# A change to a kernel

A Trainium2 kernel in raw Bass. Each change is traced through the code before it is run; then its result is given, and at the end why.

## The inputs

From the reference program:

~~~python
D_MODEL = 2048
BATCH = 1
SEQ = 256
DEPTH = 1
RMS_EPS = 1e-6
ROPE_THETA = 10000.0
MIX_WIDTH = D_MODEL
HG_WIDTH = MIX_WIDTH // 2
HG_DK = 128
HG_DV = 128
HG_HEADS = HG_WIDTH // HG_DV
HG_CHUNK = 64
NSA_WIDTH = MIX_WIDTH - HG_WIDTH
NSA_DH = 64
NSA_HEADS = NSA_WIDTH // NSA_DH
NSA_KV = 2
NSA_REP = NSA_HEADS // NSA_KV
CMP_LEN = 32
CMP_STRIDE = 16
CMP_HIDDEN = 256
SEL_LEN = 64
SEL_TOP = 16
WINDOW = 512
Q_BLOCK = 128
MEM_LEN = 256
X_HEADS = 4
X_DH = 128
D_FF = ((8 * D_MODEL // 3) + 255) // 256 * 256
IN_SIZES = (HG_HEADS * HG_DK, HG_HEADS * HG_DK, HG_WIDTH, HG_WIDTH,
            NSA_WIDTH,
            NSA_KV * NSA_DH, NSA_KV * NSA_DH,
            NSA_KV * NSA_DH, NSA_KV * NSA_DH,
            NSA_KV * NSA_DH, NSA_KV * NSA_DH,
            NSA_HEADS * 3)
D_IN = sum(IN_SIZES)
kernel_name = "hybrid_hgrn2_nsa_macaron_layer"
~~~

The reference program's inputs, by name, type and shape:

~~~text
x: float32 [1, 256, 2048]
mem: float32 [1, 256, 2048]
positions: int32 [1, 256]
ffn1_norm: float32 [1, 2048]
ffn1_w_gate: float32 [1, 2048, 5632]
ffn1_w_up: float32 [1, 2048, 5632]
ffn1_w_down: float32 [1, 5632, 2048]
mix_norm: float32 [1, 2048]
w_in: float32 [1, 2048, 5936]
hgrn_lb_logits: float32 [2, 1024]
hgrn_out_norm: float32 [1, 1024]
nsa_cmp_pe: float32 [1, 32, 64]
nsa_cmp_k_w1: float32 [1, 2048, 256]
nsa_cmp_k_w2: float32 [1, 256, 64]
nsa_cmp_v_w1: float32 [1, 2048, 256]
nsa_cmp_v_w2: float32 [1, 256, 64]
w_out: float32 [1, 2048, 2048]
xattn_norm: float32 [1, 2048]
mem_norm: float32 [1, 2048]
xattn_wq: float32 [1, 2048, 512]
xattn_wk: float32 [1, 2048, 512]
xattn_wv: float32 [1, 2048, 512]
xattn_wo: float32 [1, 512, 2048]
ffn2_norm: float32 [1, 2048]
ffn2_w_gate: float32 [1, 2048, 5632]
ffn2_w_up: float32 [1, 2048, 5632]
ffn2_w_down: float32 [1, 5632, 2048]
final_norm: float32 [2048]
~~~

## The kernel

This version passes the check below. Parts that the changes do not touch are left out, as marked.

~~~python
from contextlib import ExitStack
import concourse.bass as bass
from concourse import mybir
P = 128
F32 = mybir.dt.float32
F32R = mybir.dt.float32r
I32 = mybir.dt.int32
U8 = mybir.dt.uint8
ALU = mybir.AluOpType
ACT = mybir.ActivationFunctionType
AX_X = mybir.AxisListType.X
D = 2048
SEQ = 256
NT = SEQ // P
MEM = 256
EPS = 1e-6
D_FF = 5632
HG_HEADS, HG_D = 8, 128
HG_W = HG_HEADS * HG_D
NSA_HEADS, NSA_KV, DH = 16, 2, 64
REP = NSA_HEADS // NSA_KV
CMP_LEN, CMP_STRIDE, CMP_HIDDEN = 32, 16, 256
N_CMP = (SEQ - CMP_LEN) // CMP_STRIDE + 1
CPAD = 16
X_HEADS, X_DH = 4, 128
D_IN = 4 * HG_W + NSA_HEADS * DH + 6 * NSA_KV * DH + NSA_HEADS * 3
C_NSA = 4 * HG_W
C_KV = NSA_HEADS * DH
C_GATE = C_KV + 6 * NSA_KV * DH
W_NSA = C_GATE + NSA_HEADS * 3
W_Z = (W_NSA + 63) // 64 * 64
NEG = -1e30
TWO_PI = 6.283185307179586
PI_A = 6.28125
PI_B = 0.00193500518798828125
PI_C = TWO_PI - PI_A - PI_B
ROUND = 12582912.0
NW = 512
KT_U = 2
SLOTS = 4
KD = D // P
KF = D_FF // P
U_G = KD // KT_U
U_D = KF // KT_U
FF_CHUNKS = D_FF // NW
D_CHUNKS = D // NW
IN_GROUPS = ([(C_NSA + C_KV, NW), (C_NSA + C_KV + NW, D_IN - C_NSA - C_KV - NW),
# ... lines 48 to 51 left out
U_IN = U_DN1 + U_D * D_CHUNKS
CMP = -1
MID = ([(g, j) for g in range(5) for j in range(U_G)] + [(5, j) for j in range(6)]
       + [(CMP, j) for j in range(U_G)] + [(5, j) for j in range(6, U_G)]
       + [(g, j) for g in range(6, len(IN_GROUPS)) for j in range(U_G)])
OUT_ORDER = ([(n, j) for n in (0, 1) for j in (4, 5)] + [(n, j) for n in (0, 1) for j in (6, 7)]
             + [(n, j) for n in (2, 3) for j in (4, 5, 6, 7)])
OUT_NSA = len(OUT_ORDER)
OUT_COLS = (2, 3, 0, 1)
OUT_ORDER += [(n, j) for n in OUT_COLS for j in range(4)]
U_CMP = U_IN + MID.index((CMP, 0))
U_OUT = U_IN + len(MID)
FILL_ROPE, FILL_ROPED, FILL_Q, FILL_K, FILL_CMP = 1, 2, 2, 2, U_G
FILL_HID, FILL_KV, FILL_SC, FILL_PC = 2, 2, 2, 4
_LEFT = (len(MID) - 4 * U_G - 8 * FILL_ROPE - FILL_ROPED - FILL_Q - FILL_K - FILL_CMP - FILL_HID - FILL_KV - FILL_SC
         - FILL_PC)
SLOTS_U, SLOTS_ALL = 32, 36
ITEM_UNITS = [_LEFT * (i + 1) // SLOTS_U - _LEFT * i // SLOTS_U for i in range(SLOTS_U)]
HG_STEPS = 3 + 2 * 7
HG_FILL = (0, 1, 2, 4, 7, 10, 13, 16)
assert U_IN + 4 * U_G + 8 * FILL_ROPE + FILL_ROPED + FILL_Q + FILL_K == U_CMP
U_MEMK = U_OUT + U_G * D_CHUNKS
U_XQ = U_MEMK + U_G
U_MEMV = U_XQ + U_G
U_XO = U_MEMV + U_G
U_XOG = X_HEADS // KT_U
MEMT_AT = (7, 9, 13, 15)
U_GU2 = U_XO + U_XOG * D_CHUNKS
GATE2 = -2
XO_GATE = ((0, 0), (0, 1), (1, 0), (1, 1), (2, 0), (2, 1), (GATE2, 0), (GATE2, 1), (3, 0), (3, 1))
assert len(XO_GATE) == U_XOG * D_CHUNKS + 2
U_DN2 = U_GU2 + 2 * U_G * FF_CHUNKS
U_END = U_DN2 + U_D * D_CHUNKS
B_H1 = 0
B_MIXN = B_H1 + FF_CHUNKS
B_MIX = B_MIXN + 4
B_XAN = B_MIX + 2
B_KX = B_XAN + 4
# ... lines 90 to 92 left out
V_ROWS = 120
N_F1, N_MEM, N_MIX, N_XA, N_F2, N_FIN = range(6)
LEVELS = [1, 2, 4, 8, 16, 32, 64]
def layer_program(nc, a, c, out):
    with ExitStack() as ctx:
        def sem(name):
            return ctx.enter_context(nc.semaphore(name))
        arena = ctx.enter_context(nc.sbuf_tensor("arena", [P, 206 * 1024], U8))
        base = (nc.sbuf_base - 206 * 1024 + 63) // 64 * 64
        at = [base]
        def put(name, shape, dt, size=4):
            n = size
            for s in shape[1:]:
                n *= s
            t = nc.alloc_sbuf_tensor_at(name, shape, dt, offset=at[0])
            at[0] += (n + 31) // 32 * 32
            return t
# ... lines 110 to 151 left out
        def place(name, shape, off, dt=F32):
            n = 1 if dt == U8 else 4
            for s in shape[1:]:
                n *= s
            assert ff + off + n <= ff_end, name
            return nc.alloc_sbuf_tensor_at(name, shape, dt, offset=ff + off)
# ... lines 158 to 187 left out
        def place_xt(name, shape):
            n = 4
            for d in shape[1:]:
                n *= d
            t_ = nc.alloc_sbuf_tensor_at(name, shape, F32, offset=xt[0])
            xt[0] += n
            assert xt[0] <= xt_end, name
            return t_
        fT = place_xt("fT", [P, HG_HEADS, SEQ])
        qfT = place_xt("qfT", [P, HG_HEADS, SEQ])
        kgT = place_xt("kgT", [P, HG_HEADS, SEQ])
# ... lines 199 to 202 left out
        att = place("att", [P, HG_HEADS, NT, P], 0)
        att_x = place("att_x", [P, HG_HEADS, P], 8192)
        lvl_f32 = place("lvl_f32", [P, len(LEVELS), P // 2], 86016)
        lvl_mask = place("lvl_mask", [P, len(LEVELS), P // 2], 88064, U8)
# ... lines 207 to 213 left out
        OX = 40
        MEM_T = 28
        psum = ctx.enter_context(nc.psum_tensor("psum", [P, 8, 512], F32))
# ... lines 217 to 273 left out
        pc_ready = sem("pc_ready")
        pc_turned = sem("pc_turned")
        pcT_ready = sem("pcT_ready")
        gates_ready = sem("gates_ready")
        s_done = sem("s_done")
        s_taken = sem("s_taken")
        e_ready = sem("e_ready")
        p_ready = sem("p_ready")
        p_turned = sem("p_turned")
        pT_ready = sem("pT_ready")
        pv_done = sem("pv_done")
        o_hi = sem("o_hi")
        o_taken = sem("o_taken")
        x_part = sem("x_part")
        f_turned = sem("f_turned")
        f_sig = sem("f_sig")
        hq_turned = sem("hq_turned")
        hq_taken = sem("hq_taken")
        kf_ready = sem("kf_ready")
        dg_done = sem("dg_done")
        dg_taken = sem("dg_taken")
        qk_ready = sem("qk_ready")
        lv_done = sem("lv_done")
        lv_taken = sem("lv_taken")
        cross_done = sem("cross_done")
        cross_taken = sem("cross_taken")
        ho_done = sem("ho_done")
        ho_sq = sem("ho_sq")
        ho_gated = sem("ho_gated")
        ho_var = sem("ho_var")
        ho_std = sem("ho_std")
        g_silu = sem("g_silu")
        mix_ready = sem("mix_ready")
        qx_ready = sem("qx_ready")
        qx_turned = sem("qx_turned")
        qx_taken = sem("qx_taken")
        xs_done = sem("xs_done")
        xm_ready = sem("xm_ready")
        xe_ready = sem("xe_ready")
        xp_ready = sem("xp_ready")
        xp_turned = sem("xp_turned")
        xpT_ready = sem("xpT_ready")
        xo_done = sem("xo_done")
        xo_hi = sem("xo_hi")
        xo_lo = sem("xo_lo")
        fin_ready = sem("fin_ready")
        fin_sq = sem("fin_sq")
        fin_row = sem("fin_row")
        fn_loaded = sem("fn_loaded")
# ... lines 323 to 326 left out
        block = ctx.enter_context(nc.Block())
        def cols(w, j, c0, width):
            return w[KT_U * P * j:KT_U * P * (j + 1), c0:c0 + width].rearrange("(k p) n -> p k n", p=P)
        def dyn_cols(w, j, chunk):
            return w[KT_U * P * j:KT_U * P * (j + 1), bass.ts(chunk, NW)].rearrange("(k p) n -> p k n", p=P)
        @block.sync
        def _(sp):
            def load(u, slot, src, first=False):
                if not first:
                    sp.wait_ge(w_lo_ready, u - (SLOTS - 1))
                sp.dma_start(w_raw[:, slot, :, 0:src.shape[2]], src).then_inc(w_loaded[slot], 16)
            def load_mem(i):
                sp.dma_start(mem_x[i % 2][:], a["mem"][:, i * NW:(i + 1) * NW].rearrange("(t p) n -> p t n", p=P))\
                  .then_inc(mem_loaded[i % 2], 16)
            def load_memt(i):
                sp.dma_start(memt_raw[i % 2][:], a["memt"][4 * P * i:4 * P * (i + 1), :].rearrange("(k p) t -> p k t", p=P))\
                  .then_inc(memt_loaded[i % 2], 16)
            def load_xt(j):
                sp.dma_start(xt_raw[:, KT_U * j:KT_U * j + KT_U, :],
                             a["xt"][KT_U * P * j:KT_U * P * (j + 1), :].rearrange("(k p) t -> p k t", p=P))\
                  .then_inc(xt_loaded[j], 16)
            def gate_up(u0, wg, wu, k0):
                for k in range(k0, 2 * U_G):
                    w, j = (wg, wu)[k // U_G], k % U_G
                    u = u0 + k
                    if u < U_G:
                        load_xt(u)
                    load(u, u % SLOTS, cols(w, j, 0, NW), first=u < SLOTS)
                with sp.Fori(1, FF_CHUNKS) as ch:
                    for k, w in enumerate((wg, wu)):
                        for j in range(U_G):
                            kk = U_G * k + j
                            load(u0 + 2 * U_G * ch + kk, (u0 + kk) % SLOTS, dyn_cols(w, j, ch))
            def down(u0, w):
                for n in range(D_CHUNKS):
                    for j in range(U_D):
                        u = u0 + U_D * n + j
                        if u == U_DN1:
                            load_mem(0)
                            load_mem(1)
                        if u in (U_DN1 + 20, U_DN1 + 21):
                            sp.wait_ge(mem_sq, u - U_DN1 - 19)
                            load_mem(u - U_DN1 - 18)
                        load(u, u % SLOTS, cols(w, j, n * NW, NW))
# ... lines 371 to 373 left out
            for i, (g, j) in enumerate(MID):
                if i == 2 * U_G:
                    sp.wait_ge(z_ready, 1)
                    sp.dma_start(lvl_f32[:], c["lvl_mask"]).then_inc(mask_loaded, 16)
                src = cols(a["cw1"], j, 0, NW) if g == CMP else cols(a["w_in"], j, *IN_GROUPS[g])
                load(U_IN + i, (U_IN + i) % SLOTS, src)
# ... lines 380 to 400 left out
            for i, (c0, c1) in enumerate(((0, NW), (NW, D - NW))):
                sp.wait_ge(out_ready, i + 1)
                sp.dma_start(out[0:P, c0:c1], x[:, 0, c0:c1]).then_inc(stored, 16)
                sp.wait_ge(out_scaled, i + 1)
                sp.dma_start(out[P:SEQ, c0:c1], x[:, 1, c0:c1]).then_inc(stored, 16)
            for t in range(NT):
                sp.wait_ge(out_ready, t + 3)
# ... lines 408 to 410 left out
        def _(act):
            chain = [0]
            def link(ins):
                chain[0] += 1
                ins.then_inc(act_step, 1)
                act.wait_ge(act_step, chain[0])
            def split(u, slot, turn_no, first=False):
                act.wait_ge(w_loaded[slot], 16 * turn_no)
                if not first:
                    act.wait_ge(unit_done, u - (SLOTS - 1))
                nc.scalar.activation(w_hi[:, slot], w_raw[:, slot], ACT.Copy).then_inc(w_hi_ready, 1)
            def step(u):
                if u + SLOTS < U_END:
                    split(u + SLOTS, u % SLOTS, u // SLOTS + 2)
            mid = [0]
            def fill(n):
                for _ in range(n):
                    step(U_IN + mid[0])
                    mid[0] += 1
            def take(b, pos, dst, kt, scale=None, junk=None):
                act.wait_ge(turned, b + 1)
                if scale is None:
                    nc.scalar.activation(dst[:, kt:kt + 4, :] if isinstance(kt, int) else dst[:, bass.ts(kt[0], 4), :],
                                         turn[pos], ACT.Copy).then_inc(turn_hi, 1)
                    return
                for j in range(4):
                    last = nc.scalar.activation(dst[:, kt + j, :], turn[pos][:, j, :], ACT.Copy,
                                                scale=vec[:, scale + j:scale + j + 1])
                last.then_inc(turn_hi, 1)
            def squares(src, norm, n):
                for t in range(NT):
                    last = nc.scalar.activation(sg[:, t, :], src[:, t, n * NW:(n + 1) * NW], ACT.Square,
                                                accum_out=ss[:, norm, t, n:n + 1])
                last.then_inc(sq_done, 1)
                sq[0] += 1
                act.wait_ge(sq_done, sq[0])
            sq = [0]
            def root(norm):
                act.wait_ge(var_ready, norm + 1)
                nc.scalar.activation(std[:, norm, :], var[:, norm, :], ACT.Sqrt).then_inc(std_ready, 1)
            def load_x(n):
                act.dma_start(x[:, :, n * NW:(n + 1) * NW],
                              a["x"][:, n * NW:(n + 1) * NW].rearrange("(t p) n -> p t n", p=P))\
                   .then_inc(x_loaded[n], 16)
            def load_tables():
                act.dma_start(ident[:], c["ident"]).then_inc(ident_loaded, 16)
                act.dma_start(pos_i[:], a["pos"].rearrange("(t p) -> p t", p=P), allow_slow_non_contiguous=True)\
                   .then_inc(const_loaded, 16)
                for dst, name in ((inv_f, "inv_f"), (causal, "causal"), (cmp_add, "cmp_add"), (cmp_mul, "cmp_mul"),
                                  (diag_blk, "diag_blk")):
                    act.dma_start(dst[:], c[name]).then_inc(const_loaded, 16)
                for i, name in enumerate(("kw2", "vw2")):
                    act.dma_start(w2[:, i], a[name].rearrange("(k p) n -> p k n", p=P)).then_inc(const_loaded, 16)
            def split_cols(dst, kt, src, k0, scale, done, count=4):
                for j in range(count):
                    last = nc.scalar.activation(dst[:, kt + j, :], src[:, k0 + j, :], ACT.Copy,
                                                scale=vec[:, scale + j:scale + j + 1])
                last.then_inc(done, 1)
            def split_x(j):
                act.wait_ge(xt_loaded[j], 16)
                split_cols(xT_hi, KT_U * j, xt_raw, KT_U * j, V_F1 + KT_U * j, xs_hi, KT_U)
            def split_mem(n):
                act.wait_ge(memt_loaded[n % 2], 16 * (n // 2 + 1))
                split_cols(ffT_hi, MEM_T + 4 * n, memt_raw[n % 2], 0, V_MEM + 4 * n, memt_hi)
            def mem_squares(n):
                act.wait_ge(mem_loaded[n % 2], 16 * (n // 2 + 1))
                for t in range(NT):
                    last = nc.scalar.activation(sg[:, t, :], mem_x[n % 2][:, t, :], ACT.Square,
                                                accum_out=ss[:, N_MEM, t, n:n + 1])
                last.then_inc(mem_sq, 1)
                act.wait_ge(mem_sq, n + 1)
# ... lines 482 to 572 left out
            for b in range(2):
                act.wait_ge(q_turned, b + 1)
                nc.scalar.activation(qT[:, 4 * b:4 * b + 4, :], turn[b], ACT.Copy).then_inc(q_taken, 1)
            fill(FILL_Q)
            act.wait_ge(k_turned, 1)
            nc.scalar.activation(kT[:].rearrange("p b g s -> p (b g) s"), turn[0], ACT.Copy).then_inc(k_taken, 1)
            act.wait_ge(blk_ready, 1)
            nc.scalar.activation(blk_hi[:], blk[:], ACT.Copy).then_inc(blk_hi_ready, 1)
            fill(FILL_K)
            fill(FILL_CMP)
# ... lines 583 to 594 left out
            nc.scalar.activation(pcT[0:REP * N_CMP], psum[0:REP * N_CMP, 6, :].rearrange("p (t g s) -> p t g s", t=NT, g=2),
                                 ACT.Copy).then_inc(pcT_ready, 1)
            def width(i):
                return P if i < 8 else 2 * P
            def exps(i):
                t, h0 = i // 8, 2 * (i % 8)
                act.wait_ge(s_taken, i + 1)
                for hh in range(2):
                    for b in range(2):
                        w = width(i)
                        r = prob[i % 3][:, hh, b * w:(b + 1) * w]
                        last = nc.scalar.activation(r, r, ACT.Exp, scale=DH ** -0.5,
                                                    bias=mx[:, t, h0 + hh, b:b + 1],
                                                    accum_out=sm[:, t, h0 + hh, b:b + 1])
                last.then_inc(e_ready, 1)
            def takeT(m):
                act.wait_ge(p_turned, m + 1)
                if m >= 2:
                    act.wait_ge(pv_done, m - 1)
                w = 2 * width(m // 2)
                nc.scalar.activation(probT[:, m % 2, 0:w], psum[:, 6, 0:w], ACT.Copy).then_inc(pT_ready, 1)
            hg_at = [0]
            def recurrence_step():
                k = hg_at[0]
                hg_at[0] += 1
                if k == 0:
                    for b in range(2):
                        act.wait_ge(f_turned, b + 1)
                        nc.scalar.activation(fT[:, 4 * b:4 * b + 4, :], hturn[b], ACT.Sigmoid).then_inc(f_sig, 1)
                elif k == 1:
                    for b in range(2):
                        act.wait_ge(hq_turned, b + 1)
                        nc.scalar.activation(qfT[:, 4 * b:4 * b + 4, :], hturn[b], ACT.Copy).then_inc(hq_taken, 1)
                elif k == 2:
                    act.wait_ge(z_ready, len(IN_GROUPS))
                    for t in range(NT):
                        last = nc.scalar.activation(z_ig[:, t, HG_W:], z_ig[:, t, HG_W:], ACT.Silu)
                    last.then_inc(g_silu, 1)
            out_at = [0]
            def out_fill(n):
                for _ in range(n):
                    step(U_OUT + out_at[0])
                    out_at[0] += 1
            def slot(q):
                if q < SLOTS_U:
                    fill(ITEM_UNITS[q])
                else:
                    out_fill(1)
            def take_o(k):
                t, g = k // 2, k % 2
                act.wait_ge(pv_done, REP * (k + 1))
                nc.scalar.activation(nsa_hi[:, 4 * g:4 * g + 4, t * P:(t + 1) * P],
                                     psum[:, 7, :].rearrange("p (j s) -> p j s", s=P), ACT.Copy).then_inc(o_hi, 1)
            for i in range(18):
                slot(2 * i)
                if i >= 2:
                    takeT(2 * i - 4)
                if i >= 6 and i % 4 == 2:
                    take_o(i // 4 - 1)
                if i < 16:
                    exps(i)
                slot(2 * i + 1)
                if i >= 2:
# ... lines 658 to 664 left out
            nc.scalar.activation(att_x[:].rearrange("p h s -> p (h s)"),
                                 psum[:, 6:8, :].rearrange("p b n -> p (b n)"), ACT.Copy).then_inc(cross_taken, 1)
            out_fill(1)
            for t in range(NT):
# ... lines 669 to 698 left out
            for j in range(U_G):
                step(U_XQ + j)
                if j == 2:
                    act.wait_ge(turned, B_KX + 1)
                    nc.scalar.activation(kxT[:, 0:2, :], turn[0][:, 0:2, :], ACT.Copy).then_inc(turn_hi, 1)
            step(U_MEMV)
            step(U_MEMV + 1)
            act.wait_ge(qx_turned, 1)
            nc.scalar.activation(qxT[:], turn[0], ACT.Copy).then_inc(qx_taken, 1)
            step(U_MEMV + 2)
            for h in range(X_HEADS):
# ... lines 710 to 723 left out
            act.wait_ge(unit_done, U_MEMV + U_G)
            nc.scalar.activation(vx[:, 1, :], pair[0][:, 1, :], ACT.Copy, scale=rstd[:, N_MEM, 1:2]).then_inc(vx_ready, 1)
            step(U_MEMV + 7)
            for i in range(2):
# ... lines 728 to 751 left out
        def _(dve):
            chain = [0]
            def link(ins):
                chain[0] += 1
                ins.then_inc(dve_step, 1)
                dve.wait_ge(dve_step, chain[0])
            def split(u, slot):
                dve.wait_ge(w_hi_ready, u + 1)
                nc.vector.tensor_tensor(w_lo[:, slot], w_raw[:, slot], w_hi[:, slot].bitcast(F32), ALU.subtract)\
                  .then_inc(w_lo_ready, 1)
            def step(u):
                if u + SLOTS < U_END:
                    split(u + SLOTS, u % SLOTS)
            mid = [0]
            def fill(n):
                for _ in range(n):
                    g, j = MID[mid[0]]
                    u = U_IN + mid[0]
                    step(u)
                    mid[0] += 1
                    if g != CMP and j == U_G - 1:
                        c0, width = IN_GROUPS[g]
                        dst, d0 = ((z_n, c0 - C_NSA) if c0 >= C_NSA else
                                   (z_ig, c0 - 2 * HG_W) if c0 >= 2 * HG_W else (z_qf, c0))
                        dve.wait_ge(unit_done, u + 1)
                        for t in range(NT):
                            last = nc.vector.tensor_scalar(dst[:, t, d0:d0 + width], pair[g % 2][:, t, 0:width],
                                                           rstd[:, N_MIX, t:t + 1], None, ALU.mult)
                        last.then_inc(z_ready, 1)
# ... lines 781 to 793 left out
            def variance(norm, sq, done=None):
                dve.wait_ge(done or sq_done, sq)
                link(nc.vector.tensor_reduce(var[:, norm, :], ss[:, norm], AX_X, ALU.add))
                nc.vector.tensor_scalar(var[:, norm, :], var[:, norm, :], 1.0 / D, EPS, ALU.mult, ALU.add)\
                  .then_inc(var_ready, 1)
            def inverse(norm):
                dve.wait_ge(std_ready, norm + 1)
                nc.vector.reciprocal(rstd[:, norm, :], std[:, norm, :]).then_inc(rstd_ready, 1)
                dve.wait_ge(rstd_ready, norm + 1)
            def split_cols(lo, klo, src, k0, hi, khi, scale, done, count=4):
                for j in range(count):
                    last = nc.vector.scalar_tensor_tensor(
                        out=lo[:, klo + j, :], in0=src[:, k0 + j, :], scalar=vec[:, scale + j:scale + j + 1],
                        in1=hi[:, khi + j, :].bitcast(F32), op0=ALU.mult, op1=ALU.subtract)
                last.then_inc(done, 1)
            def split_x(j):
                dve.wait_ge(xs_hi, j + 1)
                k = KT_U * j
                split_cols(xT_lo, k, xt_raw, k, xT_hi, k, V_F1 + k, xs_lo, KT_U)
            def split_mem(n):
                dve.wait_ge(memt_hi, n + 1)
                split_cols(ffT_lo, MEM_T + 4 * n, memt_raw[n % 2], 0, ffT_hi, MEM_T + 4 * n, V_MEM + 4 * n, memt_lo)
            def lower_bound_args():
                l0, l1 = vec[:, V_LB:V_LB + 8], vec[:, V_LB + 8:V_LB + 16]
                link(nc.vector.tensor_tensor(lb_w[:, 4, :], l0, l1, ALU.max))
                nc.vector.tensor_tensor(lb_w[:, 0, :], l0, lb_w[:, 4, :], ALU.subtract)
                nc.vector.tensor_tensor(lb_w[:, 1, :], l1, lb_w[:, 4, :], ALU.subtract).then_inc(lb_exp, 1)
            def lower_bound():
                dve.wait_ge(lb_exp, 2)
                link(nc.vector.tensor_tensor(lb_w[:, 4, :], lb_w[:, 2, :], lb_w[:, 3, :], ALU.add))
                link(nc.vector.reciprocal(lb_w[:, 4, :], lb_w[:, 4, :]))
                link(nc.vector.tensor_tensor(lb_w[:, 0, :], lb_w[:, 2, :], lb_w[:, 4, :], ALU.mult))
                link(nc.vector.tensor_scalar(lb_w[:, 1, :], lb_w[:, 0, :], -1.0, 1.0, ALU.mult, ALU.add))
# ... lines 827 to 870 left out
            def residual(src, n, factor):
                for t in range(NT):
                    xc = x[:, t, n * NW:(n + 1) * NW]
                    last = nc.vector.scalar_tensor_tensor(out=xc, in0=src[:, t, :], scalar=factor, in1=xc,
                                                          op0=ALU.mult, op1=ALU.add)
                last.then_inc(x_ready, 1)
# ... lines 877 to 972 left out
            for t in range(NT):
# ... lines 974 to 981 left out
                link(nc.vector.tensor_reduce(cm, p3, AX_X, ALU.max))
                nc.vector.tensor_tensor(p3, p3, cm.unsqueeze(2).broadcast_to(sh), ALU.subtract).then_inc(sc_ready, 1)
            for t in range(NT):
                p3 = pc[:, t, :].rearrange("p (h n) -> p h n", n=N_CMP)
# ... lines 986 to 991 left out
                link(nc.vector.tensor_tensor(cs, cs, gate[:, t, :, 0], ALU.mult))
                nc.vector.tensor_tensor(p3, p3, cs.unsqueeze(2).broadcast_to(sh), ALU.mult).then_inc(pc_ready, 1)
            fill(FILL_PC)
            def maxima(i):
# ... lines 996 to 1022 left out
            def take_o(k):
                t, g = k // 2, k % 2
                dve.wait_ge(o_hi, k + 1)
                nc.vector.tensor_tensor(nsa_lo[g][:, :, t * P:(t + 1) * P],
                                        psum[:, 7, :].rearrange("p (j s) -> p j s", s=P),
                                        nsa_hi[:, 4 * g:4 * g + 4, t * P:(t + 1) * P].bitcast(F32),
                                        ALU.subtract).then_inc(o_taken, 1)
            out_at = [0]
            def out_fill(n):
                for _ in range(n):
                    i = out_at[0]
                    out_at[0] += 1
                    if i < OUT_NSA and OUT_ORDER[i] in ((0, 7), (1, 7)):
                        c = OUT_ORDER[i][0]
                        dve.wait_ge(unit_done, U_OUT + i + 1)
                        for t in range(NT):
                            xc = x[:, t, c * NW:(c + 1) * NW]
                            last = nc.vector.tensor_tensor(xc, pair[c][:, t, :], xc, ALU.add)
                        last.then_inc(x_part, 1)
                    step(U_OUT + i)
            hg_at = [0]
            def recurrence_step():
                k = hg_at[0]
                hg_at[0] += 1
                if k == 0:
                    return
                if k == 1:
                    dve.wait_ge(f_sig, 2)
# ... lines 1051 to 1053 left out
                    link(last)
                    nc.vector.tensor_scalar(kgT[:], fT[:], -1.0, 1.0, ALU.mult, ALU.add).then_inc(kf_ready, 1)
                    return
                if k == 2:
                    for b in range(4):
                        dve.wait_ge(dg_done, b + 1)
                        nc.vector.tensor_tensor(att[:, 2 * b:2 * b + 2].rearrange("p h t s -> p (h t) s"),
                                                psum[:, 4 + b, :].rearrange("p (c s) -> p c s", s=P),
                                                ident[:].unsqueeze(1).broadcast_to([P, 4, P]), ALU.mult)\
                          .then_inc(dg_taken, 1)
                    for half in range(2):
                        hs = slice(4 * half, 4 * half + 4)
                        nc.vector.tensor_tensor(qfT[:, hs], qfT[:, hs], fT[:, hs], ALU.mult).then_inc(qk_ready, 1)
                    dve.wait_ge(mask_loaded, 16)
                    link(nc.vector.tensor_copy(lvl_mask[:], lvl_f32[:]))
                    return
                n = k - 3
                l, half = n // 2, n % 2
                m = LEVELS[l]
                hs = slice(4 * half, 4 * half + 4)
                dve.wait_ge(qk_ready, n + 1)
                dve.wait_ge(lv_done, n + 1)
                q4 = qfT[:, hs].rearrange("p h (b x m) -> p (h b) x m", x=2, m=m)
                k4 = kgT[:, hs].rearrange("p h (b x m) -> p (h b) x m", x=2, m=m)
                t4 = tots[m][:, hs].rearrange("p h (b x) -> p (h b) x", x=2)
                nb = HG_HEADS // 2 * SEQ // (2 * m)
                if m < LEVELS[-1]:
                    nc.vector.tensor_tensor(tots[2 * m][:, hs].rearrange("p h b -> p (h b)"),
                                            t4[:, :, 0], t4[:, :, 1], ALU.mult)
                nc.vector.tensor_tensor(q4[:, :, 1, :], q4[:, :, 1, :],
                                        t4[:, :, 0].unsqueeze(2).broadcast_to([P, nb, m]), ALU.mult)
                nc.vector.tensor_tensor(k4[:, :, 0, :], k4[:, :, 0, :],
                                        t4[:, :, 1].unsqueeze(2).broadcast_to([P, nb, m]),
                                        ALU.mult).then_inc(qk_ready, 1)
                if l:
                    dve.wait_ge(lv_taken, n - 1)
                a5 = att[:, hs].rearrange("p h t (b x m) -> p (h t) b x m", x=2, m=m)
                m4 = lvl_mask[:, l, :].rearrange("p (b m) -> p b m", m=m).unsqueeze(1)
                nc.vector.copy_predicated(
                    a5[:, :, :, 1, :], m4.broadcast_to([P, 8, P // (2 * m), m]),
                    psum[:, 4 + n % 4, :].rearrange("p (c b m) -> p c b m", c=8, m=m)).then_inc(lv_taken, 1)
            def slot(q):
                if q < SLOTS_U:
                    fill(ITEM_UNITS[q])
                else:
                    out_fill(1)
            for i in range(18):
                if i < 16:
                    maxima(i)
                slot(2 * i)
                if i >= 6 and i % 4 == 2 and i < 18:
                    take_o(i // 4 - 1)
                if 1 <= i < 17:
                    weigh(i - 1)
                slot(2 * i + 1)
            take_o(3)
            for k in range(HG_STEPS):
                recurrence_step()
                if k - 1 in HG_FILL:
                    out_fill(1)
            out_fill(2)
            dve.wait_ge(g_silu, 1)
            for t in range(NT):
                dve.wait_ge(ho_sq, t + 1)
                link(nc.vector.tensor_reduce(hst[:, 0, t, :], fT[:, 4 * t:4 * t + 4, :].rearrange("p h (x d) -> p (h x) d", x=2),
# ... lines 1119 to 1123 left out
            for t in range(NT):
# ... lines 1125 to 1127 left out
                o3v = z_ig[:, t, HG_W:].rearrange("p (h d) -> p h d", d=HG_D)
                last = nc.vector.tensor_tensor(o3v, o3v, hst[:, 3, t, :].unsqueeze(2).broadcast_to([P, HG_HEADS, HG_D]),
                                               ALU.mult)
            last.then_inc(mix_ready, 1)
# ... lines 1132 to 1192 left out
            def residual_xo(n, u):
                dve.wait_ge(unit_done, u + 1)
                residual(pair[(n + 1) % 2], n, 1.0)
# ... lines 1196 to 1227 left out
        def _(pe):
            def unit(u, slot, hi, khi, lo, klo, dst, width, first, last):
                pe.wait_ge(w_lo_ready, u + 1)
                for kk in range(KT_U):
                    for t in range(NT):
                        ts = slice(t * P, (t + 1) * P)
                        passes = ((hi[:, khi + kk, ts], w_hi), (hi[:, khi + kk, ts], w_lo), (lo[:, klo + kk, ts], w_hi))
                        for n, (act_t, w) in enumerate(passes):
                            mm = nc.tensor.matmul(dst[:, t, 0:width], act_t, w[:, slot, kk, 0:width],
                                                  start=(first and kk == 0 and n == 0),
                                                  stop=(last and kk == KT_U - 1 and n == 2))
                mm.then_inc(unit_done, 1)
            def batch(b, pos, src, wait_taken=True):
                if wait_taken:
                    pe.wait_ge(turn_lo, b)
                for j in range(4):
                    for t in range(NT):
                        tr = nc.tensor.transpose(turn[pos][:, j, t * P:(t + 1) * P], src(j, t), ident[:])
                tr.then_inc(turned, 1)
            def x_tiles(n):
                return lambda j, t: x[:, t, (4 * n + j) * P:(4 * n + j + 1) * P]
# ... lines 1249 to 1301 left out
            def fill(n):
                for _ in range(n):
                    g, j = MID[mid[0]]
                    u = U_IN + mid[0]
                    mid[0] += 1
                    if g == CMP:
                        if j == 0:
                            pe.wait_ge(z_ready, 5)
                        pe.wait_ge(w_lo_ready, u + 1)
                        for kk in range(KT_U):
                            for n_, (tok, w) in enumerate(((blk_hi, w_hi), (blk_hi, w_lo), (blk_lo, w_hi))):
                                mm = nc.tensor.matmul(psum[0:66, 0, :], tok[:, 2 * j + kk, :], w[:, u % SLOTS, kk, :],
                                                      start=(j == 0 and kk == 0 and n_ == 0),
                                                      stop=(j == U_G - 1 and kk == KT_U - 1 and n_ == 2))
                        mm.then_inc(unit_done, 1)
                        continue
                    if j == 0:
                        if g < 2:
                            pe.wait_ge(x_ready, 3 + g)
                        else:
                            pe.wait_ge(z_ready, g - 1)
                        if g == 6:
                            pe.wait_ge(hid_ready, 1)
                    if g == 0 and j % 2 == 0:
                        pe.wait_ge(turn_lo, B_MIXN + j // 2 + 1)
                    unit(u, u % SLOTS, xT_hi, 2 * j, xT_lo, 2 * j, pair[g % 2], IN_GROUPS[g][1],
                         j == 0, j == U_G - 1)
# ... lines 1329 to 1342 left out
            for b in range(2):
                for g in range(NSA_KV):
                    for t in range(NT):
                        k0 = C_KV + 256 * (b + 1) + g * DH
                        for half in range(2):
                            mm = nc.tensor.matmul(turn[0][half * DH:(half + 1) * DH, 2 * b + g, t * P:(t + 1) * P],
                                                  z_n[:, t, k0:k0 + DH], ident[:], start=True, stop=True)
            mm.then_inc(k_turned, 1)
            pe.wait_ge(q_taken, 2)
            for xk in range(2):
                for g in range(NSA_KV):
                    for t in range(NT):
                        for par in range(2):
                            c0 = (2 * xk + g) * P + t * (P // 2)
                            k0 = C_KV + xk * 128 + g * DH
                            mm = nc.tensor.matmul(psum[par * DH:(par + 1) * DH, 6, c0:c0 + P // 2],
                                                  z_n[:, t, k0:k0 + DH], ident[:, par::2], start=True, stop=True)
            mm.then_inc(tok_turned, 1)
            fill(FILL_K)
            pe.wait_ge(blk_lo_ready, 1)
# ... lines 1363 to 1375 left out
            for g in range(NSA_KV):
                for k in range(2):
                    mm = nc.tensor.matmul(psum[0:REP * N_CMP, 5, 64 + g * DH:64 + (g + 1) * DH], hid_rep[:, k, g, :],
                                          w2[:, 1, k, :], start=(k == 0), stop=(k == 1))
            mm.then_inc(kvc_done, 1)
            fill(FILL_SC)
            pe.wait_ge(kvc_ready, 1)
            for t in range(NT):
                for h in range(NSA_HEADS):
                    r = slice((h % 2) * DH, (h % 2 + 1) * DH)
                    c0 = (t * REP + h // 2) * N_CMP
                    mm = nc.tensor.matmul(psum[:, 6 + h % 2, c0:c0 + N_CMP], qT[r, h // 2, t * P:(t + 1) * P],
                                          kcT[r, (h // REP) * CPAD:(h // REP) * CPAD + N_CMP], start=True, stop=True)
                mm.then_inc(sc_done, 1)
            fill(FILL_PC)
            for t in range(NT):
# ... lines 1392 to 1397 left out
            def scores(i):
                t, h0 = i // 8, 2 * (i % 8)
                w = P if t == 0 else 2 * P
                if i:
                    pe.wait_ge(s_taken, i)
                for hh in range(2):
                    h = h0 + hh
                    r = slice((h % 2) * DH, (h % 2 + 1) * DH)
                    for b in range(2):
                        mm = nc.tensor.matmul(psum[:, 4 + hh, b * w:(b + 1) * w], qT[r, h // 2, t * P:(t + 1) * P],
                                              kT[r, b, h // REP, 0:w], start=True, stop=True)
                mm.then_inc(s_done, 1)
            def turn_p(m):
                i, hh = m // 2, m % 2
                w = P if i < 8 else 2 * P
                pe.wait_ge(p_ready, i + 1)
                if m == 0:
                    pe.wait_ge(pcT_ready, 1)
                else:
                    pe.wait_ge(pT_ready, m)
                for k in range(2 * w // P):
                    tr = nc.tensor.transpose(psum[:, 6, k * P:(k + 1) * P], prob[i % 3][:, hh, k * P:(k + 1) * P], ident[:])
                tr.then_inc(p_turned, 1)
            def values(i):
# ... lines 1422 to 1426 left out
                if r == 0:
                    if k:
                        pe.wait_ge(o_taken, k)
                    for j in range(REP // 2):
                        nc.tensor.matmul(psum[:, 7, j * P:(j + 1) * P], v_blk[0:REP * N_CMP, g, j * P:(j + 1) * P],
                                         pcT[0:REP * N_CMP, t, g, :], start=(j == 0), stop=False,
                                         skip_group_check=True)
                for b in range(2):
                    for kk in range(nk):
                        for hh in range(2):
                            c0 = C_KV + 256 * (b + 1) + 128 + g * DH
                            mm = nc.tensor.matmul(psum[hh * DH:(hh + 1) * DH, 7, (r // 2) * P:(r // 2 + 1) * P],
                                                  z_n[:, kk, c0:c0 + DH],
                                                  probT[:, hh, (b * nk + kk) * P:(b * nk + kk + 1) * P], start=False,
                                                  stop=(b == 1 and kk == nk - 1), skip_group_check=True)
                mm.then_inc(pv_done, 2)
            hg_at = [0]
            def recurrence_step():
                k = hg_at[0]
                hg_at[0] += 1
                if k == 0:
                    pe.wait_ge(z_ready, len(IN_GROUPS))
                if k < 2:
                    for b in range(2):
# ... lines 1451 to 1454 left out
                        for j in range(4):
                            for t in range(NT):
                                c0 = (HG_W if k == 0 else 0) + (4 * b + j) * HG_D
                                tr = nc.tensor.transpose(hturn[b][:, j, t * P:(t + 1) * P],
                                                         z_qf[:, t, c0:c0 + HG_D], ident[:])
                        tr.then_inc(f_turned if k == 0 else hq_turned, 1)
                    return
                if k == 2:
                    pe.wait_ge(kf_ready, 1)
                    pe.wait_ge(hq_taken, 2)
                    for b in range(4):
                        for hh in range(2):
                            for t in range(NT):
                                h, ts = 2 * b + hh, slice(t * P, (t + 1) * P)
                                mm = nc.tensor.matmul(psum[:, 4 + b, (2 * hh + t) * P:(2 * hh + t + 1) * P],
                                                      kgT[:, h, ts], qfT[:, h, ts], start=True, stop=True)
                        mm.then_inc(dg_done, 1)
                    return
                n = k - 3
                half, m = n % 2, LEVELS[n // 2]
                pe.wait_ge(qk_ready, n + 1)
                if n < 4:
                    pe.wait_ge(dg_taken, n + 1)
                else:
                    pe.wait_ge(lv_taken, n - 3)
                for hh in range(4):
                    h = 4 * half + hh
                    for t in range(NT):
                        q_late = qfT[:, h, t * P:(t + 1) * P].rearrange("p (b x m) -> p b x m", x=2, m=m)[:, :, 1, :]
                        c0 = (2 * hh + t) * (P // 2)
                        mm = nc.tensor.matmul(psum[:, 4 + n % 4, c0:c0 + P // 2].rearrange("p (b m) -> p b m", m=m),
                                              kgT[:, h, t * P:(t + 1) * P], q_late, start=True, stop=True)
                mm.then_inc(lv_done, 1)
            out_at = [0]
            def out_fill(n):
                for _ in range(n):
                    i = out_at[0]
                    c, j = OUT_ORDER[i]
                    u = U_OUT + i
                    out_at[0] += 1
                    if i < OUT_NSA:
                        if j % 2 == 0:
                            pe.wait_ge(o_taken, 3 if j == 4 else 4)
                            if c >= 2 and j == 4:
                                pe.wait_ge(x_part, c - 1)
                            if c < 2 and j == 4:
                                pe.wait_ge(z_ready, len(IN_GROUPS) - 1 + c)
                        unit(u, u % SLOTS, nsa_hi, 2 * (j - 4), nsa_lo[j // 6], 2 * (j % 2), pair[c % 2], NW,
                             j == 4, c < 2 and j == 7)
                        continue
                    if j == 0 and c < 2:
                        pe.wait_ge(x_ready, 4 + c + 1)
                    if c == OUT_COLS[0] and j % 2 == 0:
                        pe.wait_ge(turn_lo, B_MIX + j // 2 + 1)
                    unit(u, u % SLOTS, mix_hi, 2 * j, mix_lo, 2 * j, pair[c % 2], NW, c < 2 and j == 0, j == 3)
            def slot(q):
                if q < SLOTS_U:
                    fill(ITEM_UNITS[q])
                else:
                    out_fill(1)
            for i in range(18):
                if i < 16:
                    scores(i)
                slot(2 * i)
                if i >= 2:
                    turn_p(2 * i - 4)
                    if i > 2:
                        values(i - 3)
                slot(2 * i + 1)
                if i >= 2:
                    turn_p(2 * i - 3)
            values(15)
            for k in range(HG_STEPS):
                recurrence_step()
                if k in HG_FILL:
                    out_fill(1)
            pe.wait_ge(qk_ready, 2 * len(LEVELS) + 2)
            pe.wait_ge(lv_taken, 2 * len(LEVELS) - 2)
            for h in range(HG_HEADS):
                mm = nc.tensor.matmul(psum[:, 6 + h // 4, (h % 4) * P:(h % 4 + 1) * P], kgT[:, h, 0:P],
                                      qfT[:, h, P:SEQ], start=True, stop=True)
            mm.then_inc(cross_done, 1)
            out_fill(1)
            pe.wait_ge(lv_taken, 2 * len(LEVELS))
            for t in range(NT):
                if t:
                    pe.wait_ge(cross_taken, 1)
                for h in range(HG_HEADS):
                    dst = psum[:, 4 + 2 * t + h // 4, (h % 4) * P:(h % 4 + 1) * P]
                    vs = slice(h * HG_D, (h + 1) * HG_D)
                    mm = nc.tensor.matmul(dst, att[:, h, t, :], z_ig[:, t, vs], start=True, stop=(t == 0))
                    if t == 1:
                        mm = nc.tensor.matmul(dst, att_x[:, h, :], z_ig[:, 0, vs], start=False, stop=True)
                mm.then_inc(ho_done, 1)
            out_fill(2)
            pe.wait_ge(mix_ready, 1)
            for m in range(2):
                batch(B_MIX + m, m,
                      lambda j, t: z_ig[:, t, HG_W + (4 * m + j) * P:HG_W + (4 * m + j + 1) * P], False)
            out_fill(1)
            for i in range(D_CHUNKS):
                out_fill(3)
                if i:
                    pe.wait_ge(x_ready, 4 + i)
                    batch(B_XAN + i - 1, 0, x_tiles(OUT_COLS[i - 1]))
                out_fill(1)
            pe.wait_ge(x_ready, 4 + 3)
            for j in range(U_G):
# ... lines 1563 to 1578 left out
            def value_unit(j):
                u = U_MEMV + j
                unit(u, u % SLOTS, ffT_hi, MEM_T + 2 * j, ffT_lo, MEM_T + 2 * j, pair[0], NW, j == 0, j == U_G - 1)
# ... lines 1582 to 1591 left out
            for h in range(X_HEADS):
                for t in range(NT):
                    mm = nc.tensor.matmul(psum[:, 4 + h, t * MEM:(t + 1) * MEM], qxT[:, h, t * P:(t + 1) * P],
                                          kxT[:, h, :], start=True, stop=True)
                mm.then_inc(xs_done, 1)
            value_unit(3)
            value_unit(4)
# ... lines 1599 to 1609 left out
            for h in range(X_HEADS):
# ... lines 1611 to 1614 left out
                if h % 2:
                    mm.then_inc(xo_done, 1)
            for i, (n, j) in enumerate(XO_GATE):
                u = U_XO + i
# ... lines 1619 to 1652 left out
    half = DH // 2
# ... lines 1654 to 1663 left out
def kernel(**inputs):
# ... lines 1665 to 1684 left out
    for name, value in laid.items():
        arrays["in_" + name] = np.ascontiguousarray(value)
        given[name] = nc.dram_tensor("in_" + name, arrays["in_" + name].shape,
                                     mybir.dt.from_np(arrays["in_" + name].dtype), kind="ExternalInput").ap()
    for name, value in constants().items():
        arrays["c_" + name] = value
        tables[name] = nc.dram_tensor("c_" + name, value.shape, mybir.dt.from_np(value.dtype),
                                      kind="ExternalInput").ap()
    out = nc.dram_tensor("out", (SEQ, D), F32, kind="ExternalOutput").ap()
# ... lines 1694 to 1697 left out
~~~

## The check

Each version is built for the chip and then run in the instruction-level simulator with its race detector on. The run must end, and the outputs must be finite and agree with the reference within bounds. A version can fail by a data race, a semaphore race, a deadlock, NaN or inf, wrong values, a read of memory that it has not written, or a refusal by the build. The simulator fills memory that was never written with NaN and refuses most reads of bytes that still belong to an earlier tile.

## Change 1, to the kernel above

~~~diff
--- before.py
+++ after.py
@@ -630,6 +630,13 @@
                     for t in range(NT):
                         last = nc.scalar.activation(z_ig[:, t, HG_W:], z_ig[:, t, HG_W:], ACT.Silu)
                     last.then_inc(g_silu, 1)
+                elif k >= 15:
+                    n, half = k - 3, (k - 3) % 2
+                    act.wait_ge(dg_taken, 4)
+                    act.wait_ge(lv_done, n + 1)
+                    nc.scalar.activation(att[0:P // 2, 4 * half:4 * half + 4, :, P // 2:P].rearrange("p h t s -> p (h t) s"),
+                                         psum[0:P // 2, 4 + n % 4, :].rearrange("p (c s) -> p c s", s=P // 2),
+                                         ACT.Copy).then_inc(lv_taken, 1)
             out_at = [0]
             def out_fill(n):
                 for _ in range(n):
@@ -1087,11 +1094,16 @@
                                         ALU.mult).then_inc(qk_ready, 1)
                 if l:
                     dve.wait_ge(lv_taken, n - 1)
-                a5 = att[:, hs].rearrange("p h t (b x m) -> p (h t) b x m", x=2, m=m)
-                m4 = lvl_mask[:, l, :].rearrange("p (b m) -> p b m", m=m).unsqueeze(1)
-                nc.vector.copy_predicated(
-                    a5[:, :, :, 1, :], m4.broadcast_to([P, 8, P // (2 * m), m]),
-                    psum[:, 4 + n % 4, :].rearrange("p (c b m) -> p c b m", c=8, m=m)).then_inc(lv_taken, 1)
+                if m == P // 2:
+                    return
+                for s in range(2):
+                    rows, qs = slice(s * P // 2, (s + 1) * P // 2), slice(s * P // 4, (s + 1) * P // 4)
+                    a6 = att[rows, hs].rearrange("p h t (s b x m) -> p (h t) s b x m", s=2, x=2, m=m)
+                    m4 = lvl_mask[rows, l, qs].rearrange("p (b m) -> p b m", m=m).unsqueeze(1)
+                    last = nc.vector.copy_predicated(
+                        a6[:, :, s, :, 1, :], m4.broadcast_to([P // 2, 8, P // (4 * m), m]),
+                        psum[rows, 4 + n % 4, 0:2 * P].rearrange("p (c b m) -> p c b m", c=8, m=m))
+                last.then_inc(lv_taken, 1)
             def slot(q):
                 if q < SLOTS_U:
                     fill(ITEM_UNITS[q])
@@ -1480,10 +1492,17 @@
                 for hh in range(4):
                     h = 4 * half + hh
                     for t in range(NT):
-                        q_late = qfT[:, h, t * P:(t + 1) * P].rearrange("p (b x m) -> p b x m", x=2, m=m)[:, :, 1, :]
-                        c0 = (2 * hh + t) * (P // 2)
-                        mm = nc.tensor.matmul(psum[:, 4 + n % 4, c0:c0 + P // 2].rearrange("p (b m) -> p b m", m=m),
-                                              kgT[:, h, t * P:(t + 1) * P], q_late, start=True, stop=True)
+                        if m == P // 2:
+                            c0 = (2 * hh + t) * m
+                            mm = nc.tensor.matmul(psum[0:m, 4 + n % 4, c0:c0 + m], kgT[:, h, t * P:t * P + m],
+                                                  qfT[:, h, t * P + m:(t + 1) * P], start=True, stop=True)
+                            continue
+                        for s in range(2):
+                            r0, c0 = t * P + s * P // 2, (2 * hh + t) * (P // 4)
+                            q_late = qfT[:, h, r0:r0 + P // 2].rearrange("p (b x m) -> p b x m", x=2, m=m)[:, :, 1, :]
+                            mm = nc.tensor.matmul(
+                                psum[s * P // 2:(s + 1) * P // 2, 4 + n % 4, c0:c0 + P // 4].rearrange("p (b m) -> p b m", m=m),
+                                kgT[:, h, r0:r0 + P // 2], q_late, start=True, stop=True)
                 mm.then_inc(lv_done, 1)
             out_at = [0]
             def out_fill(n):
~~~

### Trace

1. The diff, in its order.
 - ACT `recurrence_step` gains a branch for `k >= 15` (n = 12, 13). It waits `dg_taken` 4 and `lv_done` n+1, copies PSUM bank 4 + n%4, rows 0:64, into `att` rows 0:64, columns 64:128, and increments `lv_taken`.
 - DVE `recurrence_step`: for m = 64 it returns after the multiplies and the `lv_taken` wait. For smaller m, two `copy_predicated` on 64 rows each replace the one on 128; the second increments `lv_taken`.
 - PE `recurrence_step`: for m = 64 each product is 64 rows by 64 columns. For smaller m there are two products of 64 rows by 32 columns. `lv_done` is unchanged.

2. PE shapes. For m = 1, hh = 0, t = 0, s = 1: r0 = 64, c0 = 0. The output is partitions 64:128, columns 0:32, viewed as 32 blocks of 1. `q_late` takes 64 columns as 32 blocks of (2, 1) and keeps the odd ones, so 32 values. For m = 32 it is one block of 32. The last trip, hh = 3, t = 1, has c0 = 7·32 = 224 and ends at 256, which is the `0:2 * P` that DVE reads. For m = 64 the last c0 is 7·64 = 448 and ends at 512, one full bank. Stationary `kgT` slices have 64 columns and the output starts at partition 0 or 64, both legal tile starts. Each product is a lone `start=True, stop=True` group, so the Trainium skill's PSUM rule, that `first_mm` clears bits and not data, harms nothing here. These shapes fit.

3. DVE shapes. `a6` splits 128 columns into s = 2, b, x = 2, m with b = 32/m; m = 1 gives 32 and m = 32 gives 1. The mask broadcasts to [64, 8, 32/m, m], and PSUM reads as c = 8, b = 32/m. Mask columns 0:32 belong to queries below 64 and 32:64 to the rest, matching `qs`. Rows start at 0 or 64 for output, mask and PSUM alike. Destinations and data are fp32 and the mask is U8, as before. Legal.

4. Are values preserved? For m ≤ 32, a key and a query in one block of 2m lie in the same half of 64, so only the two diagonal half-blocks are needed. For m = 64, keys 0:64 pair with queries 64:128, and the whole block is valid, so an unmasked copy is right. Rows 64:128, columns 0:64 keep the zeros from the `ident` multiply. With correct ordering the numbers agree.

5. Can ACT's write hit a DVE write to `att`? The smaller levels write rows 0:64 with columns 0:64, and rows 64:128 with columns 64:128. ACT writes rows 0:64, columns 64:128. Only the `ident` products cover those bytes, and `act.wait_ge(dg_taken, 4)` follows all four. The later reader on PE waits `lv_taken` for 14, which needs both ACT increments and all twelve from DVE. That final total closes this suspicion.

6. Who now increments `lv_taken`? DVE for n = 0..11 (12 increments), ACT for n = 12, 13. The total is 14, as before, so nothing starves if ACT makes its 17 steps; its driving loop is partly left out, and so is part of `recurrence_step`.

7. Is ACT's first increment ordered after DVE's last ones? PE at n = 12 waits `qk_ready` 13 and `lv_taken` 9. `qk_ready` starts with 2 from k = 2, and each n adds one, so 13 arrives with DVE's multiply at n = 10. That multiply stands before DVE's copy for n = 10. PE can therefore run n = 11 (`qk_ready` 12, `lv_taken` 8) and n = 12, post `lv_done` 13, and ACT can copy bank 4 and increment. Nothing ACT waits on needs the copies of n = 10 and n = 11.

8. Numbers at that point. DVE has posted 10 (n = 0..9). The eleventh count may be DVE's n = 10 or ACT's n = 12. DVE at n = 12 runs `dve.wait_ge(lv_taken, n - 1)`, that is 11, retained before the `return`. It can be met by 11 DVE increments, or by 10 of them and one from ACT. DVE's preceding waits, `qk_ready` 13 and `lv_done` 13, do not prove that its own n = 10 copy completed. The same holds at n = 13 with value 12: DVE's n = 11 increment, or ACT's n = 12, or even both ACT increments, since PE n = 13 needs `qk_ready` 14 (DVE multiply of n = 11) and `lv_taken` 10.

9. Does another line order the two engines' increments? `dg_taken` 4 is from k = 2 and long past. `lv_done` 13 carries only the multiply of n = 10. None closes it; the threshold no longer names a producer.

10. Does this become a data race too? PE n = 13 reuses bank 5 after `lv_taken` 10; DVE's n = 9 copy precedes the n = 10 multiply in DVE's strict FIFO queue, which `qk_ready` 13 covers. The cross products overwrite banks 6 and 7 after `lv_taken` 12 and `qk_ready` 16. DVE's copies of n = 10 and 11 stand before the multiply of n = 13 in the same queue. The Trainium skill calls the queue strict FIFO, but it also warns that same-engine order does not make a dependent access safe. The count 12 alone could be 10 from DVE plus 2 from ACT, so only the `qk_ready` wait protects banks 6 and 7. Damage to data is unlikely; the count itself is ambiguous.

11. Could it hang? DVE waits for 11 and 12 are met by its own increments, PE's 10 and 12 likewise, and ACT's branch waits only on earlier DVE and PE work. No cycle appears in the printed lines.

12. Weighing. Shapes, values and `att` regions hold. The fault is the shared `lv_taken`: unordered increments from ACT and DVE can each meet intermediate waits at 11 and 12. It follows from the wait graph whatever the timing, so a race detector should report it first. A data race on banks 6 and 7 ranks second. The forecast is a semaphore race, with some doubt about how strictly the detector treats waits whose guarded accesses are otherwise ordered.

Verdict before the run: it fails with a semaphore race (chance of passing: 22 in 100).

### Result

The version failed with a semaphore race.

~~~text
SemaphoreRace: DVE (I-4284) waits for semaphore $190 lv_taken >= 11, which can be met by DVE (I-4267) (incremented it to 11) and also by Activation (I-2259) (incremented it to 13): on hardware the wait may pass after either.
~~~

## Trying a fix

Step 8 found it: DVE I-4284 is the n = 12 wait for `lv_taken` 11, met by DVE's I-4267 or ACT's I-2259, here 13th. ACT's increments need ordering after DVE's twelve; a wait in ACT's branch also covers DVE's and PE's waits for 12.

~~~diff
--- before.py
+++ after.py
@@ -634,4 +634,5 @@
                     n, half = k - 3, (k - 3) % 2
                     act.wait_ge(dg_taken, 4)
+                    act.wait_ge(lv_taken, n)
                     act.wait_ge(lv_done, n + 1)
                     nc.scalar.activation(att[0:P // 2, 4 * half:4 * half + 4, :, P // 2:P].rearrange("p h t s -> p (h t) s"),
~~~

ACT now waits for 12, then 13, so its increments are the 13th and 14th, ordered after those that each wait for 11 or 12 counts. DVE posts its twelfth at n = 11 without needing either ACT copy, so the printed lines show no cycle. Remaining risks are ACT's left-out driving loop and a second fault, perhaps in the 64-row products or copies, that the first one hid. Chance of passing: 85 in 100.

The patched version passed the check.

The run confirms the finding of step 8: one added wait in ACT's branch ends the semaphore race. It does not show what a chip does, as the patched version was not run on one. The patch cures the fault and keeps the whole change, but adds more order than the data need. ACT's n = 12 copy gives up its possible overlap with DVE's copies of n = 10 and 11, whose bytes in `att` are disjoint from its own.

## Why change 1 failed

The rule, from the message, is that a wait must not be one that an increment of one engine and, in its place, an unordered increment of another engine can each meet. An increment that a wait does not count is safe when it is ordered after the wait or after the increments counted. Before the change DVE made all 14 increments, in its own order.

Harm on a chip is not run and not settled: `qk_ready` 16 and VectorE's strict FIFO queue likely suffice for banks 6 and 7.

The trace in hindsight. The forecast before the first run was right, by the right cause. Steps 7 and 8 decided it.

Step 9 is false in "carries only the multiply of n = 10": PE's n = 12 also waits for `lv_taken` 9, so `lv_done` 13 carries that count too. Nine still leaves the copies of n = 10 and 11 uncovered, so the finding stands.

The result settles step 12's doubt about how strictly the detector treats such waits. Steps 8 and 10 go too far in letting both ACT increments join only ten from DVE. ACT's second increment needs `qk_ready` 14, from DVE's n = 11 multiply, which stands behind the n = 10 copy in the strict FIFO queue, so the mixed count of 12 is 11 plus 1. No such mix is possible in the patched version, where ACT's increments are the 13th and 14th. Step 6 leaned on ACT's left-out driving loop; the passing run shows that both ACT increments arrive.

To carry over. When part of a counted chain moves to another engine but keeps its semaphore, take every intermediate wait, not just the final total, and check that each increment of the new engine that the wait does not count is ordered after the wait or after the increments that it counts.
